# A change to a kernel

A Trainium2 kernel in raw Bass. Each change is traced through the code before it is run; then its result is given, and at the end why.

## The inputs

From the reference program:

~~~python
D_MODEL = 1024
BATCH = 1
SEQ = 256
DEPTH = 2
CHUNK = 64
Q_BLOCK = 128
NORM_EPS = 1e-6
D_RNN = D_MODEL
LRU_BLOCKS = 16
LRU_BLOCK_DIM = D_RNN // LRU_BLOCKS
CONV_WIDTH = 4
LRU_C = 8.0
DIFF_HEADS = 8
DIFF_HEAD_DIM = D_MODEL // DIFF_HEADS // 2
DIFF_WIDTH = DIFF_HEADS * 2 * DIFF_HEAD_DIM
SWA_Q_HEADS = 16
SWA_KV_HEADS = 2
SWA_HEAD_DIM = 64
SWA_GROUP = SWA_Q_HEADS // SWA_KV_HEADS
WINDOW = 128
WINDOW_CHUNKS = WINDOW // CHUNK
REL_BUCKETS = 32
REL_MAX_DISTANCE = 1024
N_ATTN_HEADS = DIFF_HEADS + SWA_Q_HEADS
N_BRANCHES = 3
PEER_HEADS = 8
PEER_N_KEYS = 128
PEER_N_EXPERTS = PEER_N_KEYS * PEER_N_KEYS
PEER_TOPK = 16
PEER_D_KEY = 256
PEER_HALF = PEER_D_KEY // 2
PEER_BLOCK = 128
SPLITS = (D_RNN, D_RNN, DIFF_WIDTH, DIFF_WIDTH, DIFF_WIDTH,
          SWA_Q_HEADS * SWA_HEAD_DIM, SWA_KV_HEADS * SWA_HEAD_DIM, SWA_KV_HEADS * SWA_HEAD_DIM)
D_IN_PROJ = sum(SPLITS)
kernel_name = "hybrid_lru_diffattn_swa_peer_block"
~~~

The reference program's inputs, by name, type and shape:

~~~text
x: float32 [1, 256, 1024]
rel_bias: float32 [32, 24]
final_norm_g: float32 [1024]
norm_mix_g: float32 [2, 1024]
w_in: float32 [2, 1024, 6400]
conv_w: float32 [2, 4, 1024]
conv_b: float32 [2, 1024]
lru_wx: float32 [2, 16, 64, 64]
lru_bx: float32 [2, 16, 64]
lru_wa: float32 [2, 16, 64, 64]
lru_ba: float32 [2, 16, 64]
lru_a_param: float32 [2, 1024]
diff_lambda: float32 [2, 4, 64]
diff_subln_g: float32 [2, 128]
swa_sinks: float32 [2, 16]
w_gate: float32 [2, 1024, 3072]
b_gate: float32 [2, 3072]
w_branch: float32 [2, 3, 1024, 1024]
w_out: float32 [2, 1024, 1024]
norm_ffn_g: float32 [2, 1024]
peer_wq: float32 [2, 1024, 2048]
peer_subkeys: float32 [2, 8, 2, 128, 128]
peer_u: float32 [2, 16384, 1024]
peer_v: float32 [2, 16384, 1024]
~~~

## The kernel

This version passes the check below. Parts that the changes do not touch are left out, as marked.

~~~python
import concourse.bass as bass
from concourse import mybir
from contextlib import ExitStack
import numpy as np
F32 = mybir.dt.float32
F32R = mybir.dt.float32r
U32 = mybir.dt.uint32
I32 = mybir.dt.int32
BF16 = mybir.dt.bfloat16
ALU = mybir.AluOpType
ACT = mybir.ActivationFunctionType
AX = mybir.AxisListType.X
P = 128
DEPTH = 2
# ... lines 15 to 24 left out
TOPK = 16
PEER_HEADS = 8
KEYS = 128
# ... lines 28 to 36 left out
N_WQ = 16
N_U = KEYS
N_V = KEYS
T_LRUX, T_LRUG, T_DQ, T_DK, T_DV, T_SQ, T_SK, T_SV = 0, 8, 16, 24, 32, 40, 48, 49
MIX_BLOCKS = N_IN + N_GATE + N_BRANCH + N_OUT
# ... lines 42 to 48 stand in the diff
OWN_PICKS = P // LANE_GROUPS
RING = 4
def block_of(n):
    j = n % OWN_PICKS
    return 66 + j * 55 // (OWN_PICKS - 1) if n >= OWN_PICKS else j * 61 // (OWN_PICKS - 1)
N_REL = 384
N_BIAS = HEADS_DIFF + HEADS_SWA
CAND_N = [TOPK // (i + 1) for i in range(TOPK)]
CAND_OFF = [sum(CAND_N[:i]) for i in range(TOPK)]
N_CAND = sum(CAND_N)
PAIR_RANKS = sum(n > 1 for n in CAND_N)
ROUND_HEADS = (4, 4, 8)
N_ROUNDS = len(ROUND_HEADS)
ROUND_UNIT = [sum(ROUND_HEADS[:r]) for r in range(N_ROUNDS)]
BUILD_BLOCKS, SOFT_BLOCKS = 2, 2
ROUND_AT = [6 * ROUND_UNIT[r] + (BUILD_BLOCKS + SOFT_BLOCKS) * r for r in range(N_ROUNDS)]
def spread(ap, dim, n):
    shape = list(ap.shape)
    shape[dim] = n
    return ap.to_broadcast(shape)
class Flag:
    def __init__(self, sem):
        self.sem, self.base = sem, 0
# ... lines 72 to 75 left out
        self.eng, self.sem = eng, sem
        self.base, self.turn, self.per, self.n = 0, None, 0, 0
# ... lines 78 to 85 left out
        self.base, self.turn, self.per, self.n = self.base + self.n, turn, per, 0
    def leave(self, turns):
        assert self.n == self.per, (self.n, self.per)
        self.base, self.turn, self.n = self.base + turns * self.per, None, 0
# ... lines 90 to 97 left out
def trunk(nc, stream, u_rows, ffn_g, vecs, cst, rel_bias, bucket_onehot, lam_consts, final_g, diff_lambda, sinks,
          lru_w, subkeys, x_in, out):
    top = ExitStack()
    def sb(stack, name, shape, dt=F32):
        return stack.enter_context(nc.sbuf_tensor(name, shape, dt))
    with top:
        def sem(name):
            return top.enter_context(nc.semaphore(name))
        flags, place = [], Place()
        def flag(name, mix=0, peer=0):
            f = Flag(sem(name))
            flags.append((f, mix, peer))
            return f
# ... lines 111 to 114 left out
        x = sb(top, "x", [P, TT, D])
        consts = sb(top, "consts", [P, N_CST])
        vecs_sb = sb(top, "vecs_sb", [P, DEPTH, N_VEC])
        raw = sb(top, "raw", [P, 2, 2, D])
        w_hi = sb(top, "w_hi", [P, 4, 512], F32R)
        w_lo = sb(top, "w_lo", [P, 4, 512], F32R)
        h_hi = sb(top, "h_hi", [P, DC, SEQ], F32R)
        h_lo = sb(top, "h_lo", [P, DC, SEQ], F32R)
        a_hi = sb(top, "a_hi", [P, 2, SEQ], F32R)
        a_lo = sb(top, "a_lo", [P, 2, SEQ], F32R)
        ss = sb(top, "ss", [P, TT, 2])
        ms = sb(top, "ms", [P, TT])
# ... lines 127 to 133 stand in the diff
        tdram = nc.dram_tensor("rel_line", (N_BIAS, N_REL), F32, kind="Internal").ap()
        hankel = nc.dram_tensor("rel_hankel", (N_BIAS, P, SEQ), F32, kind="Internal").ap()
        feat_dram = [nc.dram_tensor(f"feat{l}", (P, N_FEAT, P), BF16, kind="Internal").ap() for l in range(DEPTH)]
        spread_w = [nc.dram_tensor(f"spread_w{l}", (P, KEYS, P), F32, kind="Internal").ap() for l in range(DEPTH)]
        raw_in = [sem(f"raw_in{i}") for i in range(4)]
        w_hi_done, w_parts, w_used = sem("w_hi_done"), sem("w_parts"), sem("w_used")
        s_act, s_dve, s_top = sem("s_act"), sem("s_dve"), sem("s_top")
# ... lines 141 to 143 left out
        up_read = flag("up_read", N_IN + N_GATE + N_BRANCH, N_WQ + N_U)
        a_hi_done, a_parts = flag("a_hi_done", N_OUT, N_V), flag("a_parts", N_OUT, N_V)
        sq_done, ms_done, rstd_done = flag("sq_done", 2 * TT, 2 * TT), flag("ms_done", TT, TT), flag("rstd_done", TT, TT)
        diag_done, tp_done = flag("diag_done", TT, TT), flag("tp_done", DC, DC)
        h_hi_done, h_done = flag("h_hi_done", DC, DC), flag("h_done", DC, DC)
        acc_done, x_done = flag("acc_done", 2 * TT, 2 * TT), flag("x_done", 2 * TT, 2 * TT)
        small_in = flag("small_in", 4 * 16)
        lam_sum, lam_exp, lam_done = flag("lam_sum", 1), flag("lam_exp", 1), flag("lam_done", 1)
        conv_done, lru_mm, lru_sig = flag("conv_done", DC), flag("lru_mm", DC), flag("lru_sig", DC)
        lru_xg, lru_exp, lru_u = flag("lru_xg", DC), flag("lru_exp", DC), flag("lru_u", DC)
        lru_sqrt, lru_done, lru_out = flag("lru_sqrt", DC), flag("lru_done", 1), flag("lru_out", DC)
        vt_done, vt_read = flag("vt_done", 1), flag("vt_read", 1)
        vn_read = flag("vn_read", 4)
        sk_turned = flag("sk_turned", 4 * 16)
        hank_in = [flag(f"hank_in{i}", 8 * 16) for i in range(2)]
        masked, sink_in = flag("masked", 16), flag("sink_in", HEADS_DIFF)
        scored, ttr_done = flag("scored", 64), flag("ttr_done", 64)
        exp_done, attn_done = flag("exp_done", 32), flag("attn_done", 32)
        pt_done, pt_read, pv_done, pv_read = flag("pt_done", 32), flag("pt_read", 32), flag("pv_done", 32), flag("pv_read", 32)
        on_sum, on_pow, on_done, ot_done, ot_read = flag("on_sum", 1), flag("on_pow", 1), flag("on_done", 2), flag("ot_done", 4), flag("ot_read", 4)
        o_hi_done, o_parts, gate_done = flag("o_hi_done", 8), flag("o_parts", 12), flag("gate_done", 4)
        mix_done = flag("mix_done", 1)
        keys_in = flag("keys_in", 0, 16)
        sc_done, sc_read = flag("sc_done", 0, 8), flag("sc_read", 0, 8)
        lists_in, lists_top, lists_out = flag("lists_in", 0, 16), flag("lists_top", 0, 16), flag("lists_out", 0, 2 * N_ROUNDS)
        cand_done, cand_in, cand_top = flag("cand_done", 0, N_ROUNDS), flag("cand_in", 0, TT * PEER_HEADS + N_ROUNDS), flag("cand_top", 0, TT * PEER_HEADS)
        soft_in, soft_out, routed = flag("soft_in", 0, N_ROUNDS), flag("soft_out", 0, N_ROUNDS), flag("routed", 0, 1)
        zeros_set, cleared = sem("zeros_set"), flag("cleared", 16 * 16)
        mass_done, scattered = flag("mass_done", 0, N_ROUNDS - 1), flag("scattered", 0, 16 * P)
        spread_in = [flag(f"spread_in{i}", 0, 8 * 16) for i in range(2)]
        spread_done = flag("spread_done", 0, 16)
        rt_done, picks_in = flag("rt_done", 0, 2), flag("picks_in", 0, 1)
# ... lines 176 to 181 stand in the diff
        row_used, own_gelu = flag("row_used", 0, 2 * OWN_PICKS), flag("own_gelu", 0, 1)
        def load_pairs(sp, first, end):
            def load(p, slot):
                g = p + place.first // 2
# ... lines 186 to 280 left out
        def norm_pool(pool):
            for t in range(TT):
                pool.wait_ge(ms_done.sem, ms_done.base + t + 1)
                pool.tensor_tensor(rstd[:, t:t + 1], ms[:, t:t + 1], halfpow[:, 0:1], ALU.pow).then_inc(rstd_done.sem, 1)
        def norm_diag(dve, diag):
            for t in range(TT):
                norm_rstd(dve, t)
                dve.tensor_scalar(diag[:, t, :], ident, rstd[:, t:t + 1], None, ALU.mult).then_inc(diag_done.sem, 1)
# ... lines 289 to 297 left out
        def norm_pe(pe, diag, place_of):
            def turn(c, t):
                at = P * place_of[t]
                return pe.matmul(bank[2 + c % 6][:, at:at + P], x[:, t, P * c:P * c + P], diag[:, t, :], start=True, stop=True)
# ... lines 302 to 316 left out
        def add_to_x(dve, acc):
            for t in range(TT):
                for k in range(2):
                    part = x[:, t, 512 * k:512 * k + 512]
                    dve.wait_ge(acc_done.sem, acc_done.base + 2 * t + k + 1)
                    dve.tensor_tensor(part, part, acc[2 * t + k][:, :], ALU.add).then_inc(x_done.sem, 1)
        def one(ap):
            return ap.rearrange("p o s -> p (o s)")
        with ExitStack() as part:
            sb(part, "below", [P, N_IN, SEQ])
            onehot_sb = sb(part, "onehot_sb", [32, N_REL])
            rel_sb = sb(part, "rel_sb", [32, N_BIAS])
            line_sb = sb(part, "line_sb", [N_BIAS, N_REL])
# ... lines 330 to 335 left out
            def start_scalar(act):
                act.dma_start(rel_sb[:], rel_bias).then_inc(rel_in, 16)
                act.dma_start(onehot_sb[:], bucket_onehot).then_inc(rel_in, 16)
                act.dma_start(consts[:], cst[:, 0:N_CST]).then_inc(const_in, 16)
# ... lines 340 to 360 left out
        with ExitStack() as part:
            proj = sb(part, "proj", [P, N_IN, SEQ])
            gates = sb(part, "gates", [P, N_GATE, SEQ])
            o_hi = sb(part, "o_hi", [P, N_BRANCH, SEQ], F32R)
            o_lo = sb(part, "o_lo", [P, N_BRANCH, SEQ], F32R)
            mix = sb(part, "mix", [P, DC, SEQ])
            o_own = sb(part, "o_own", [P, TT, D])
            v_swa = sb(part, "v_swa", [P, TT, P])
            hank = sb(part, "hank", [P, 2, 2, SEQ])
            pr = sb(part, "pr", [P, 2, 784])
            small = sb(part, "small", [P, 128])
            lru_st = sb(part, "lru_st", [P, 2, 2, P])
# ... lines 373 to 405 left out
            def mix_sync(sp, layer):
                if layer:
                    wait_x(sp, False, 1, 1)
                sp.dma_start(hank[:, 0, 0, :], spread(diff_lambda[layer:layer + 1], 0, P)).then_inc(small_in.sem, 16)
                sp.dma_start(nsink, spread(sinks[layer:layer + 1], 0, P)).then_inc(small_in.sem, 16)
                sp.dma_start(lam_c, spread(lam_consts[layer:layer + 1], 0, P)).then_inc(small_in.sem, 16)
# ... lines 412 to 432 left out
                at = PAIRS_SPLIT(0)
                load_pairs(sp, 26, at)
                for m in range(-1, 16):
                    if m + 3 < 16:
                        sp.wait_ge(ttr_done.sem, ttr_done.base + 4 * (m + 2))
# ... lines 438 to 441 left out
                            for side in range(2):
                                sp.dma_start(skd[64 * side:64 * side + 64, g, :], proj[64 * g:64 * g + 64, T_SK, :]).then_inc(sk_turned.sem, 16)
                    if m >= 0:
                        load_pairs(sp, at, PAIRS_SPLIT(m + 1))
# ... lines 446 to 452 stand in the diff
                        pool.memset(hank[0:64, s, 0, 192:256], MASKED).then_inc(masked.sem, 1)
                        continue
                    if i >= 1:
                        pool.wait_ge(sink_in.sem, sink_in.base + i)
                    pool.memset(hank[0:64, s, :, 192:256], MASKED)
                    pool.memset(hank[64:128, s, :, 64:128], MASKED).then_inc(masked.sem, 1)
                    pool.wait_ge(masked.sem, masked.base + m + 1)
                    if i >= 2:
                        pool.wait_ge(exp_done.sem, exp_done.base + 2 * (m - 1))
# ... lines 462 to 473 stand in the diff
                vec = vecs_sb[:, layer, :]
                norm_squares(act, layer == 0, mix)
                if layer == 0:
# ... lines 477 to 495 left out
                table_of(act, ch, ACT.Gelu_apprx_tanh)
                project(T_LRUG, 8, ACT.Gelu_apprx_tanh, False)
# ... lines 498 to 553 left out
                def exps(m, t):
# ... lines 555 to 558 left out
                    act.wait_ge(ttr_done.sem, ttr_done.base + 4 * m + 2 * t + 2)
# ... lines 560 to 639 left out
            def mix_vector(dve, ch, layer):
# ... lines 641 to 740 left out
                def logits(m):
# ... lines 742 to 747 left out
                    for t in range(TT):
                        lo, hi = keys_of(swa, t)
                        f = 0 if t else P
                        for c in range(2):
                            at = 2 * t + c
                            dve.wait_ge(scored.sem, scored.base + 4 * m + 3 + c)
                            dve.tensor_tensor_reduce(out=prob(s, t)[:, c, lo:hi], in0=bank[2 + 2 * s + c][:, P * t + lo:P * t + hi],
                                                     in1=hank[:, s, c if swa else 0, lo + f:hi + f], scale=-SCALE,
                                                     scalar=nsink[:, 2 * (m - HEADS_DIFF) + c:2 * (m - HEADS_DIFF) + c + 1] if swa else 3e38,
                                                     op0=ALU.add, op1=ALU.min, accum_out=nmax[s][:, at:at + 1]).then_inc(ttr_done.sem, 1)
# ... lines 758 to 820 left out
                for k in range(8, 16):
# ... lines 822 to 824 left out
                    if k in (8, 9):
                        dve.wait_ge(on_pow.sem, on_pow.base + 1)
                        half = slice(8 * (k - 8), 8 * (k - 8) + 8)
                        dve.tensor_tensor(on[:, half, :], on[:, half, :], spread(orstd[:, half].rearrange("p (a o) -> p a o", o=1), 2, P), ALU.mult).then_inc(on_done.sem, 1)
# ... lines 829 to 860 left out
            def mix_tensor(pe, layer):
# ... lines 862 to 877 left out
                def scores(m):
# ... lines 879 to 881 left out
                    if m >= 2:
                        pe.wait_ge(ttr_done.sem, ttr_done.base + 4 * (m - 1))
# ... lines 884 to 890 left out
                def transpose_p(m):
                    s, swa = m % 2, m >= HEADS_DIFF
                    for t in range(TT):
# ... lines 894 to 896 left out
                        for c in range(2 if swa else 1):
                            for kt in range(t + 1):
                                at = P * (2 * c + kt)
                                ins = pe.transpose(bank[6 + t][:, at:at + P], prob(s, t)[:, c, P * kt:P * kt + P], ident)
# ... lines 901 to 967 left out
                down_block(pe, B_OUT, B_OUT % 4, 0, bank[2:6], True, MIX_COLS)
                blocks_loop(pe, B_OUT + 1, N_OUT - 2, lambda k, blk, ring, n, i: down_block(pe, blk, ring, k + 1, bank[2:6], False, MIX_COLS))
                down_last(pe, MIX_BLOCKS - 1, (MIX_BLOCKS - 1) % 4, N_OUT - 1, bank[2:6], MIX_COLS)
        with ExitStack() as part:
# ... lines 972 to 980 stand in the diff
            turned = sb(part, "turned", [P, N_FEAT, P], BF16)
            square = sb(part, "square", [P, 4 * 256])
            square_of = square[:].bitcast(BF16).rearrange("p (i n) -> p i n", i=4)
            mass = sb(part, "mass", [P, PEER_HEADS, TOPK])
            cell_at = sb(part, "cell_at", [P, PEER_HEADS, TOPK], U32)
# ... lines 986 to 995 stand in the diff
            lists = hot[:, 0, :, 0:2, :]
            again = hot[:, 1, 0, 0:2, :]
            FREE = 114
            whole_A = A[:].rearrange("p a b -> p (a b)")
            end_A = KEYS * N_DENSE
            junk = whole_A[:, 0:8 * SEQ].rearrange("p (a b) -> p a b", b=SEQ)
            keys_t = whole_A[:, end_A - 80 * P:end_A - 64 * P].rearrange("p (a k) -> p a k", k=KEYS)
            score = whole_A[:, end_A - 64 * P:end_A - 32 * P].rearrange("p (a k) -> p a k", k=KEYS)
            q_t = whole_A[:, end_A - 32 * P:end_A].rearrange("p (a s) -> p a s", s=SEQ)
            flat = whole_A[:, FREE * N_DENSE:end_A]
# ... lines 1006 to 1011 left out
            cand, cand_i = scratch(UNITS, N_CAND), scratch(UNITS, N_CAND)
            hit = scratch(TOPK, N_CAND)
            s16, i16 = scratch(2 * UNITS, TOPK), scratch(2 * UNITS, TOPK)
            sel_s, sel_i = scratch(UNITS, TOPK), scratch(UNITS, TOPK)
            B_U, B_V = N_WQ, N_WQ + N_U
            spread_tile = [h_hi[:, 4 * i:4 * i + 4, :].rearrange("p c s -> p (c s)").bitcast(F32).rearrange("p (k t) -> p k t", t=P) for i in range(2)]
            stream_rows = stream.rearrange("n b p c -> (n b p) c")
            def first_row_v(layer):
                return (layer * 2 * LAYER_PAIRS + MIX_BLOCKS + B_V) * P
            def peer_gpsimd(pool, layer):
                cells = spread_w[layer].rearrange("a b (t o) -> (a b t) o", o=1)
                def fetch_row(n):
                    i, values = n % RING, n // OWN_PICKS
                    if n >= RING:
                        pool.wait_ge(row_used.sem, row_used.base + n - RING + 1)
                    pool.indirect_dma_start(row[:, i, :], None, stream_rows if values else u_rows,
                                            bass.IndirectOffsetOnAxis(ap=lane_at[:, values, n % OWN_PICKS:n % OWN_PICKS + 1], axis=0)).then_inc(row_in[i].sem, 16)
                pool.wait_ge(cleared.sem, cleared.base)
                for h in range(PEER_HEADS):
                    if h in ROUND_UNIT:
                        pool.wait_ge(mass_done.sem, mass_done.base + ROUND_UNIT.index(h) + 1)
                    if h:
                        pool.wait_ge(scattered.sem, scattered.base + 16 * TOPK * h)
# ... lines 1035 to 1050 stand in the diff
                        pool.wait_ge(spread_done.sem, spread_done.base + i - 1)
                        fetch(i)
                        i += 1
                    fetch_row(n)
                for i in range(i, 16):
                    pool.wait_ge(spread_done.sem, spread_done.base + i - 1)
                    fetch(i)
# ... lines 1058 to 1063 stand in the diff
                else:
                    load_pairs(sp, 2, PEER_BLOCKS // 2 - 8)
                    sp.wait_ge(g_done.sem, g_done.base + N_GROUPS + 2)
                    sp.dma_start(g_all, spread(final_g, 0, P)).then_inc(gain_in, 16)
# ... lines 1068 to 1074 left out
            def end_vector(dve):
                dve.wait_ge(gain_in, 16)
                for t in range(TT):
                    norm_rstd(dve, t)
                    for k in range(2):
                        cols = slice(512 * k, 512 * k + 512)
                        dve.scalar_tensor_tensor(out=x[:, t, cols], in0=x[:, t, cols], scalar=rstd[:, t:t + 1], in1=g_all[:, cols],
                                                 op0=ALU.mult, op1=ALU.mult).then_inc(out_done, 1)
            def peer_scalar(act, ch, layer):
# ... lines 1084 to 1099 left out
                def lists_from_top(r, u):
# ... lines 1101 to 1103 left out
                    return act.activation(i16[:, 2 * u:2 * u + 2, :], best_at[:, s, :, :], ACT.Copy)
# ... lines 1105 to 1110 left out
                table_of(act, ch, ACT.Gelu_apprx_tanh)
                def read_gelu(k, ring):
                    act.wait_ge(w_used, used(k + B_U))
                    act.activation(one(A[:, bass.ds(k, 1), :]), bank[ring % 2][:, 0:N_DENSE], ACT.Gelu_apprx_tanh).then_inc(up_read.sem, 1)
                def plain(first, count):
                    blocks_loop(act, B_U + first, count, lambda k, blk, ring, n, i: (split_hi(act, blk + 1, (ring + 1) % 4), read_gelu(k + first, ring)))
                for r in range(N_ROUNDS):
                    heads = ROUND_HEADS[r]
                    at = ROUND_AT[r]
                    build = at + 2 * heads
                    pick = build + BUILD_BLOCKS
                    end = pick + 4 * heads
                    plain(at, 2)
                    for k in range(at + 2, pick):
                        ring, u = (B_U + k) % 4, (k - at - 2) // 2
                        split_hi(act, B_U + k + 1, (ring + 1) % 4)
                        if (k - at) % 2 == 0 and u < heads:
# ... lines 1128 to 1132 left out
                        if k == pick - 1:
                            act.wait_ge(cand_done.sem, cand_done.base + r + 1)
                            act.activation(lists[:, 0, 0, 0:N_CAND], cand[:, 0, :], ACT.Copy).then_inc(cand_in.sem, 1)
                        read_gelu(k, ring)
                    with act.Fori(0, heads - 1) as n:
                        for i in range(4):
                            k, ring = n * 4 + (pick + i), (B_U + pick + i) % 4
                            split_hi(act, k + (B_U + 1), (ring + 1) % 4)
                            if i == 3:
                                act.wait_ge(cand_top.sem, cand_top.base + n + (ROUND_UNIT[r] + 1))
                                act.activation(one(sel_s[:, bass.ds(n, 1), :]), best[:, 0, 0, :], ACT.Copy)
                                act.activation(lists[:, 0, 0, 0:N_CAND], one(cand[:, bass.ds(n + 1, 1), :]), ACT.Copy).then_inc(cand_in.sem, 1)
                            read_gelu(k, ring)
                    plain(end - 4, 4)
# ... lines 1147 to 1154 left out
                    split_hi(act, B_U + end + 2, (B_U + end + 2) % 4)
                    act.wait_ge(soft_in.sem, soft_in.base + r + 1)
                    act.activation(sel_s[:, 0:heads, :], sel_s[:, 0:heads, :], ACT.Exp).then_inc(soft_out.sem, 1)
                    table_of(act, ch, ACT.Gelu_apprx_tanh)
# ... lines 1159 to 1170 stand in the diff
                act.wait_ge(lanes_in.sem, lanes_in.base + 2 * LANE_GROUPS * 16)
                act.dma_start(turned[:], feat_dram[layer].rearrange("(s q) f k -> (q f) s k", q=16)).then_inc(feat_in.sem, 16)
                plain(FREE + 7, N_U - FREE - 10)
                def weighted_hot(g, s):
# ... lines 1175 to 1181 left out
                plain(N_U - 3, 1)
                weighted_hot(1, 1)
                plain(N_U - 2, 2)
# ... lines 1185 to 1194 left out
                def eights(first, end):
                    with act.Fori(0, end - first) as n:
                        for i in range(8):
                            if i == 7:
                                act.wait_ge(spread_done.sem, n + (spread_done.base + first + 2))
# ... lines 1200 to 1206 stand in the diff
                    split_hi(act, PEER_BLOCKS, PEER_BLOCKS % 4)
# ... lines 1208 to 1214 stand in the diff
                norm_lo(dve, vec[:, V_FFNG:V_FFNG + DC])
                split_half(dve, 1, 1, 1)
                ahead = lambda k, blk, ring, n, i: split_lo(dve, blk + 1, (ring + 1) % 4)
                blocks_loop(dve, 1, N_WQ - 1, ahead)
                def best_lists(r, behind_first):
                    dve.sem_clear(s_top)
                    for u in range(ROUND_HEADS[r]):
# ... lines 1222 to 1226 left out
                        at = [best_at[:, s, c, :] for c in range(2)]
# ... lines 1228 to 1230 left out
                        for c in range(2):
                            dve.max(big[c][:, 0:8], val[c]).then_inc(s_top, 1)
                        half(1)
                        for c in range(2):
                            dve.wait_ge(s_top, done + 1 + c)
                            dve.max_index(at[c][:, 0:8], big[c][:, 0:8], val[c])
                            dve.match_replace(rest[c], big[c][:, 0:8], val[c], TAKEN).then_inc(s_top, 1)
                        half(2)
                        for c in range(2):
                            dve.wait_ge(s_top, done + 3 + c)
                            dve.max(big[c][:, 8:16], rest[c]).then_inc(s_top, 1)
                        half(3)
                        for c in range(2):
                            dve.wait_ge(s_top, done + 5 + c)
                            ins = dve.max_index(at[c][:, 8:16], big[c][:, 8:16], rest[c])
# ... lines 1246 to 1250 left out
                def candidates(r):
                    heads = ROUND_HEADS[r]
                    at = B_U + ROUND_AT[r] + 2 * heads + 1
                    split_half(dve, at, at % 4, 0)
                    dve.wait_ge(lists_out.sem, lists_out.base + 2 * r + 2)
                    for i in range(PAIR_RANKS + 1):
                        m = CAND_N[i] if i < PAIR_RANKS else TOPK - PAIR_RANKS
                        o = CAND_OFF[i]
                        if i < PAIR_RANKS:
                            s1, s2 = spread(s_pair[:, 0:heads, 0, i:i + 1], 2, m), s_pair[:, 0:heads, 1, 0:m]
                            i1, i2 = spread(i_pair[:, 0:heads, 0, i:i + 1], 2, m), i_pair[:, 0:heads, 1, 0:m]
                        else:
                            s1, s2 = s_pair[:, 0:heads, 0, i:TOPK], spread(s_pair[:, 0:heads, 1, 0:1], 2, m)
                            i1, i2 = i_pair[:, 0:heads, 0, i:TOPK], spread(i_pair[:, 0:heads, 1, 0:1], 2, m)
                        dve.tensor_tensor(cand[:, 0:heads, o:o + m], s1, s2, ALU.add)
                        ins = dve.scalar_tensor_tensor(out=cand_i[:, 0:heads, o:o + m], in0=i1, scalar=float(KEYS), in1=i2, op0=ALU.mult, op1=ALU.add)
                        if i == PAIR_RANKS:
                            ins.then_inc(cand_done.sem, 1)
                        elif i in (1, 3, 5):
                            j = (i + 1) // 2
                            split_half(dve, at + j // 2, (at + j // 2) % 4, j % 2)
                def best_candidates(r):
# ... lines 1273 to 1275 left out
                    val, rest, big, at = lists[:, 0, 0, 0:N_CAND], again[:, 0, 0:N_CAND], best[:, 0, 0, :], best_at[:, 0, 0, :]
                    with dve.Fori(0, heads) as n:
                        dve.sem_clear(s_top)
# ... lines 1279 to 1281 left out
                        dve.max(big[:, 0:8], val).then_inc(s_top, 1)
                        half(1)
                        dve.wait_ge(s_top, 1)
                        dve.max_index(at[:, 0:8], big[:, 0:8], val)
                        dve.match_replace(rest, big[:, 0:8], val, TAKEN).then_inc(s_top, 1)
                        half(2)
                        dve.wait_ge(s_top, 2)
                        dve.max(big[:, 8:16], rest).then_inc(s_top, 1)
                        half(3)
                        dve.wait_ge(s_top, 3)
# ... lines 1292 to 1301 stand in the diff
                        dve.tensor_tensor(hit, hit, spread(cand_i[:, bass.ds(n, 1), :], 1, TOPK), ALU.mult).then_inc(s_top, 1)
                        half(7)
                        dve.wait_ge(s_top, 6)
                        dve.tensor_reduce(one(sel_i[:, bass.ds(n, 1), :]), hit, AX, ALU.add)
                    dve.drain()
                def soft_terms(r):
                    heads = ROUND_HEADS[r]
                    dve.wait_ge(cand_in.sem, cand_in.base + ROUND_UNIT[r] + heads + r + 1)
                    soft_max, soft_sum = best[:].rearrange("p a b c -> p (a b c)")[:, 0:heads], best_f[:, 0:heads]
                    ch(dve.tensor_copy(soft_max, sel_s[:, 0:heads, 0:1].rearrange("p u o -> p (u o)")))
                    dve.tensor_tensor(sel_s[:, 0:heads, :], sel_s[:, 0:heads, :], spread(soft_max.rearrange("p (u o) -> p u o", o=1), 2, TOPK), ALU.subtract).then_inc(soft_in.sem, 1)
                    return soft_sum
                def soft_weights(r, soft_sum, out_w):
# ... lines 1315 to 1318 left out
                    return dve.tensor_tensor(out_w, exps, spread(soft_sum.rearrange("p (u o) -> p u o", o=1), 2, TOPK), ALU.mult)
                def repeat_own():
                    dve.wait_ge(rep_mm.sem, rep_mm.base + 1)
                    dve.wait_ge(gain_row_in.sem, gain_row_in.base + 16)
                    for k in range(2):
                        cols = slice(512 * k, 512 * k + 512)
                        ins = dve.tensor_tensor(h_rep[:, cols], row[:, 0, cols], bank[4 + k][:, :], ALU.mult)
                    ins.then_inc(rep_done.sem, 1)
# ... lines 1327 to 1333 stand in the diff
                    ch(dve.tensor_copy(key, num))
                    ch(dve.tensor_scalar(code, code, float(KEYS), float(first_row_v(layer)), ALU.mult, ALU.add))
                    dve.scalar_tensor_tensor(out=lane_at[:, 1, :], in0=key, scalar=float(1 - KEYS * KEYS), in1=code, op0=ALU.mult, op1=ALU.add).then_inc(lanes_done.sem, 1)
                def masses(r):
                    if r == 0:
                        repeat_own()
                    if r >= 0:
                        soft_weights(r, best_f[:, 0:ROUND_HEADS[r]], mass[:, ROUND_UNIT[r]:ROUND_UNIT[r + 1], :]).then_inc(mass_done.sem, 1)
                for r in range(N_ROUNDS):
# ... lines 1343 to 1350 left out
                    if r < N_ROUNDS - 1:
                        mine = slice(ROUND_UNIT[r], ROUND_UNIT[r + 1])
                        dve.tensor_scalar(cell_at[:, mine, :], sel_i[:, 0:ROUND_HEADS[r], :], float(P), consts[:, C_ROW:C_ROW + 1], ALU.mult, ALU.add)
# ... lines 1354 to 1357 left out
                ch(dve.tensor_copy(whole, sel_i2))
                ch(dve.tensor_scalar(whole, whole, 7, None, ALU.logical_shift_right))
                ch(dve.tensor_copy(picks[:, 0, :], whole))
                half(2)
                ch(dve.scalar_tensor_tensor(out=picks[:, 1, :], in0=picks[:, 0, :], scalar=-float(KEYS), in1=sel_i2, op0=ALU.mult, op1=ALU.add))
                half(3)
                soft_weights(N_ROUNDS - 1, soft_sum, picks[:, 2, :].rearrange("p (h k) -> p h k", h=PEER_HEADS)).then_inc(routed.sem, 1)
                dve.memset(feats[:, 3:N_FEAT, :], 1.0)
                ch(dve.tensor_scalar(feats[:, 0, :], picks[:, 1, :], -float(KEYS // 2), None, ALU.add))
                ch(dve.tensor_tensor(picks[:, 1, :], feats[:, 0, :], feats[:, 0, :], ALU.mult))
                ch(dve.tensor_copy(feats[:, 1, :], picks[:, 1, :]))
                dve.tensor_tensor(feats[:, 2, :], picks[:, 1, :], feats[:, 1, :], ALU.subtract).then_inc(feat_done.sem, 1)
                for j in range(4, 16):
                    half(j)
                for i in range(2):
# ... lines 1373 to 1379 stand in the diff
                def weigh(g, s):
                    dve.wait_ge(g_done.sem, g_done.base + g + 3)
                    a = A[:, :, bass.ds(g * 4, 4)]
                    dve.tensor_tensor(a, a, bank[2 + s][:, :].rearrange("p (k j) -> p j k", k=4), ALU.mult).then_inc(g_read.sem, 1)
                for b in range(B_U + FREE + 1, B_V + 1):
                    split_lo(dve, b, b % 4)
                    if b == B_V - 5:
                        dve.wait_ge(picks_in.sem, picks_in.base + 1)
# ... lines 1388 to 1393 stand in the diff
                    plain_hot(n * 2 + 2, 0)
                    weigh(n * 2 + 1, 1)
                    plain_hot(n * 2 + 3, 1)
                weigh(N_GROUPS - 2, 0)
# ... lines 1398 to 1403 left out
                def wait_row(n):
                    dve.wait_ge(row_in[n % RING].sem, row_in[n % RING].base + 16 * (n // RING + 1))
                def row_dot(j):
                    wait_row(j)
                    row_j = row[:, j % RING, :]
                    dve.scalar_tensor_tensor(out=row_j, in0=row_j, scalar=1.0, in1=h_rep[:], op0=ALU.mult, op1=ALU.mult, accum_out=dots[:, j:j + 1]).then_inc(row_used.sem, 1)
                def row_add(j):
                    n = OWN_PICKS + j
# ... lines 1412 to 1414 left out
                    dve.scalar_tensor_tensor(out=own, in0=row[:, n % RING, :], scalar=dots[:, j:j + 1], in1=own, op0=ALU.mult, op1=ALU.add).then_inc(row_used.sem, 1)
# ... lines 1416 to 1418 left out
                ch(dve.tensor_scalar(turn_own, iota, consts[:, C_LANE:C_LANE + 1], None, ALU.is_equal))
                for k in range(N_V - 1):
                    if k % 8 == 3 and k < 120:
                        spread_product((k + 5) // 8)
                    split_lo(dve, B_V + k + 1, (k + 1) % 4)
# ... lines 1424 to 1430 stand in the diff
                        if k == block_of(OWN_PICKS + j):
                            row_add(j)
                if layer + 1 < DEPTH:
                    split_lo(dve, PEER_BLOCKS, PEER_BLOCKS % 4)
                add_to_x(dve, bank[4:8])
            def peer_tensor(pe, layer):
# ... lines 1437 to 1452 left out
                pe.wait_ge(rep_scaled.sem, rep_scaled.base + 1)
                pe.wait_ge(sc_read.sem, sc_read.base + 4)
                for k in range(2):
                    ins = pe.matmul(bank[4 + k][:, :], turn_own, x[:, 1, 512 * k:512 * k + 512], start=True, stop=True)
                ins.then_inc(rep_mm.sem, 1)
                blocks_loop(pe, B_U, FREE, up_dense)
                pe.wait_ge(routed.sem, routed.base + 1)
                pe.wait_ge(rep_done.sem, rep_done.base + 1)
                for i in range(2):
                    pe.transpose(bank[4 + i][:, 0:P], picks[:, 2 * i, :], ident).then_inc(rt_done.sem, 1)
                blocks_loop(pe, B_U + FREE, N_U - FREE - 4, up_dense)
# ... lines 1464 to 1472 left out
                pe.wait_ge(feat_in.sem, feat_in.base + 2 * 16)
# ... lines 1474 to 1487 left out
                down_block(pe, B_V, 0, 0, bank[4:8], True, PEER_COLS)
                blocks_loop(pe, B_V + 1, N_V - 2, lambda k, blk, ring, n, i: down_block(pe, blk, ring, k + 1, bank[4:8], False, PEER_COLS))
                pe.wait_ge(row_used.sem, row_used.base + 2 * OWN_PICKS)
                for k in range(2):
                    pe.matmul(bank[6 + k][:, :], turn_own, own[:, 512 * k:512 * k + 512], start=False, stop=False)
# ... lines 1493 to 1545 left out
def buckets():
    rel = np.arange(N_REL) - (SEQ - 1)
    n = np.abs(rel)
    large = 8 + (np.log(np.maximum(n, 1).astype(np.float32) / 8) / np.float32(np.log(128.0)) * 8).astype(np.int32)
    bucket = np.where(rel > 0, 16, 0) + np.where(n < 8, n, np.minimum(large, 15))
    return (bucket[None, :] == np.arange(32)[:, None]).astype(np.float32)
def constants():
    c = np.zeros((P, N_CST_ALL), np.float32)
    c[:, C_ID:C_ID + P] = np.eye(P)
    c[:, C_IOTA:C_IOTA + P] = np.arange(P)
    c[:, C_ROW] = np.arange(P)
    c[:, C_LANE] = np.arange(P) % N_OWN
    c[:, C_REP:C_REP + P] = c[:, C_ROW:C_ROW + 1] == c[:, C_LANE][None, :]
    j = np.arange(KEYS) - KEYS // 2
    top = bf16_bits((j * j).astype(np.float32))
    rest = bf16_bits((j * j).astype(np.float32) - (top.astype(np.uint32) << 16).view(np.float32))
    by_feat = np.zeros((N_FEAT, KEYS), np.uint16)
    by_feat[0], by_feat[1:3], by_feat[3], by_feat[4] = bf16_bits((-2 * j).astype(np.float32)), bf16_bits(np.ones(KEYS, np.float32)), top, rest
    square = np.zeros((4, 4, N_FEAT, 4, 4, KEYS), np.uint16)
# ... lines 1565 to 1571 stand in the diff
def kernel(**inputs):
    import math
    import concourse.bacc as _bacc
    from concourse.bass_utils import run_bass_kernel_spmd as _run
    a = {k: np.asarray(v) for k, v in inputs.items()}
    def up(w):
        return np.ascontiguousarray(w.reshape(DC, P, -1, P).transpose(2, 1, 0, 3)).reshape(-1, P, D)
    blocks = []
    for l in range(DEPTH):
        w_in = up(a["w_in"][l])
        w_in[T_DV:T_DV + 8] = a["w_in"][l][:, P * T_DV:P * (T_DV + 8)].reshape(DC, P, D)
        blocks += [w_in, up(a["w_gate"][l])] + [up(a["w_branch"][l, b]) for b in BRANCHES]
        blocks += [a["w_out"][l].reshape(DC, P, D), up(a["peer_wq"][l])]
        u = a["peer_u"][l].reshape(P, KEYS, DC, P)
        blocks.append(u.transpose(1, 3, 2, 0).reshape(KEYS, P, D))
        blocks.append(a["peer_v"][l].reshape(P, KEYS, D).transpose(1, 0, 2))
    stream = np.concatenate(blocks).reshape(DEPTH * LAYER_PAIRS, 2, P, D)
    def cols(v):
        return v.reshape(DEPTH, -1, P).transpose(0, 2, 1)
    vecs = np.concatenate([cols(a[n]) for n in ("norm_mix_g", "conv_w", "conv_b", "lru_bx", "lru_ba", "lru_a_param", "b_gate",
                                                "norm_ffn_g", "diff_subln_g")], axis=2)
    lru = np.stack([a["lru_wx"], a["lru_wa"]], axis=3)
    lru = lru.reshape(DEPTH, DC, 2, 64, 2, 64).transpose(0, 2, 3, 1, 4, 5).reshape(DEPTH, P, DC, 2, 64)
    subk = a["peer_subkeys"].reshape(DEPTH, 2 * PEER_HEADS, KEYS, P).transpose(0, 3, 1, 2)
    init = [0.8 - 0.6 * math.exp(-0.3 * l) for l in range(DEPTH)]
    arrays = {
        "stream": stream, "u_rows": a["peer_u"].reshape(-1, D), "ffn_g": a["norm_ffn_g"], "vecs": vecs, "cst": constants(), "rel_bias": a["rel_bias"], "bucket_onehot": buckets(),
        "lam_consts": np.array([[i, 1.0 - i] for i in init], np.float32), "final_g": a["final_norm_g"].reshape(1, D),
        "diff_lambda": a["diff_lambda"].reshape(DEPTH, -1), "sinks": a["swa_sinks"], "lru_w": lru, "subkeys": subk,
        "x_in": a["x"].reshape(SEQ, D),
    }
    arrays = {k: np.ascontiguousarray(v) for k, v in arrays.items()}
# ... lines 1604 to 1608 left out
    return r.results[0]["out"].reshape(1, SEQ, D)
~~~

## The check

Each version is built for the chip and then run in the instruction-level simulator with its race detector on. The run must end, and the outputs must be finite and agree with the reference within bounds. A version can fail by a data race, a semaphore race, a deadlock, NaN or inf, wrong values, a read of memory that it has not written, or a refusal by the build. The simulator fills memory that was never written with NaN and refuses most reads of bytes that still belong to an earlier tile.

## Change 1, to the kernel above

~~~diff
--- before.py
+++ after.py
@@ -42,7 +42,7 @@
 PEER_BLOCKS = N_WQ + N_U + N_V
 LAYER_PAIRS = (MIX_BLOCKS + PEER_BLOCKS) // 2
 V_MIXG, V_CONVW, V_CONVB, V_BX, V_BA, V_APAR, V_BGATE, V_FFNG, V_SUBLN, N_VEC = 0, 8, 40, 48, 56, 64, 72, 96, 104, 105
-C_ID, C_IOTA, C_ROW, C_REP, C_LANE, N_CST, C_SQUARE, N_CST_ALL = 0, 128, 256, 257, 385, 386, 386, 1410
+C_ID, C_IOTA, C_ROW, C_LANE, N_CST, C_SQUARE, C_REP, N_CST_ALL = 0, 128, 256, 257, 258, 258, 1282, 1410
 N_FEAT = 8
 N_DENSE = SEQ - N_OWN
 LANE_GROUPS = P // N_OWN
@@ -127,7 +127,7 @@
         rstd = sb(top, "rstd", [P, TT])
         warm = sb(top, "warm", [P, 1])
         halfpow = sb(top, "halfpow", [P, 16])
-        zeros = sb(top, "zeros", [P, 128])
+        zeros = sb(top, "zeros", [P, 512])
         bank = [top.enter_context(nc.psum_tensor(f"bank{i}", [P, 512], F32)) for i in range(8)]
         ident = consts[:, C_ID:C_ID + P]
         iota = consts[:, C_IOTA:C_IOTA + P]
@@ -176,6 +176,7 @@
         feat_done, feat_out, feat_in = flag("feat_done", 0, 1), flag("feat_out", 0, 16), flag("feat_in", 0, 2 * 16)
         dist_done, hot_act, hot_done = flag("dist_done", 0, N_GROUPS), flag("hot_act", 0, N_GROUPS), flag("hot_done", 0, N_GROUPS)
         g_done, g_read = flag("g_done", 0, N_GROUPS), flag("g_read", 0, N_GROUPS)
+        own_in = flag("own_in", 0, 16)
         gain_row_in, rep_scaled, rep_mm, rep_done = flag("gain_row_in", 0, 16), flag("rep_scaled", 0, 1), flag("rep_mm", 0, 1), flag("rep_done", 0, 1)
         lanes_in, lanes_done = flag("lanes_in", 0, 2 * LANE_GROUPS * 16), flag("lanes_done", 0, 1)
         row_in = [flag(f"row_in{i}", 0, 2 * OWN_PICKS // RING * 16) for i in range(RING)]
@@ -446,7 +447,14 @@
                         at = PAIRS_SPLIT(m + 1)
                 load_pairs(sp, at, MIX_BLOCKS // 2 + 2)
             def mix_gpsimd(pool, layer):
+                if layer == 0:
+                    pool.memset(zeros[:], 0.0).then_inc(zeros_set, 1)
+                    pool.wait_ge(zeros_set, 1)
                 for m in range(16):
+                    if m:
+                        pool.wait_ge(ttr_done.sem, ttr_done.base + 4 * m)
+                    pool.dma_start(spread_w[layer][8 * m:8 * m + 8].rearrange("e (a b) t -> (e a) (b t)", a=16).rearrange("p (n f) -> p n f", f=512),
+                                   spread(zeros[:].rearrange("p (n f) -> p n f", n=1), 1, 2)).then_inc(cleared.sem, 16)
                     i, s = m - HEADS_DIFF, m % 2
                     pool.wait_ge(hank_in[s].sem, hank_in[s].base + 16 * (m // 2 + 1))
                     if i < 0:
@@ -462,12 +470,6 @@
                     ns = nsink[:, 2 * i:2 * i + 2].rearrange("p (c o) -> p c o", o=1)
                     pool.tensor_copy(prob(s, 0)[:, :, P:P + 1], ns)
                     pool.tensor_copy(prob(s, 1)[:, :, 2 * P:2 * P + 1], ns).then_inc(sink_in.sem, 1)
-                if layer == 0:
-                    pool.memset(zeros[:], 0.0).then_inc(zeros_set, 1)
-                    pool.wait_ge(zeros_set, 1)
-                for i in range(16):
-                    pool.dma_start(spread_w[layer][8 * i:8 * i + 8].rearrange("e (a b) t -> (e a) (b t)", a=16).rearrange("p (n f) -> p n f", f=128),
-                                   spread(zeros[:].rearrange("p (n f) -> p n f", n=1), 1, 8)).then_inc(cleared.sem, 16)
                 pool.wait_ge(on_sum.sem, on_sum.base + 1)
                 pool.tensor_tensor(orstd, oss, halfpow[:, 0:16], ALU.pow).then_inc(on_pow.sem, 1)
             def mix_scalar(act, ch, layer):
@@ -972,9 +974,6 @@
             A = sb(part, "A", [P, KEYS, N_DENSE])
             row = sb(part, "row", [P, RING, D])
             h_rep = sb(part, "h_rep", [P, D])
-            lane = sb(part, "lane", [P, 2, OWN_PICKS])
-            lane_at = sb(part, "lane_at", [P, 2, OWN_PICKS], U32)
-            dots = sb(part, "dots", [P, OWN_PICKS])
             picks = sb(part, "picks", [P, 3, P])
             picks_t = sb(part, "picks_t", [P, 2, P])
             feats = sb(part, "feats", [P, N_FEAT, P], BF16)
@@ -986,10 +985,13 @@
             hot = sb(part, "hot", [P, 2, 2, 4, P])
             best = sb(part, "best", [P, 2, 2, TOPK])
             best_at = sb(part, "best_at", [P, 2, 2, TOPK], U32)
-            best_f = sb(part, "best_f", [P, TOPK])
+            best_f = feats[:, N_FEAT - 1, 0:2 * TOPK].bitcast(F32)
             diag_peer = picks[:, 0:2, :]
             g_all, own = [hot[:].rearrange("p a b c d -> p (a b c d)")[:, D * i:D * i + D] for i in range(2)]
             turn_own = picks[:, 2, :]
+            lane_at = picks[:, 0, 0:2 * OWN_PICKS].bitcast(U32).rearrange("p (i n) -> p i n", i=2)
+            lane = picks[:, 1, 0:2 * OWN_PICKS].rearrange("p (i n) -> p i n", i=2)
+            dots = picks[:, 0, 2 * OWN_PICKS:3 * OWN_PICKS]
             own_at = turned[:, 0:2, :].rearrange("p a b -> p (a b)").bitcast(F32)
             first_of = best_at[:].rearrange("p a b c -> p (a b c)")[:, 0:OWN_PICKS].bitcast(I32)
             whole = feats[:, 0:2, :].rearrange("p a b -> p (a b)").bitcast(I32)
@@ -1035,16 +1037,16 @@
                     for r in range(TOPK):
                         pool.indirect_dma_start(cells, bass.IndirectOffsetOnAxis(ap=cell_at[:, h, r:r + 1], axis=0), mass[:, h, r:r + 1], None,
                                                 compute_op=ALU.add).then_inc(scattered.sem, 16)
-                pool.wait_ge(lanes_done.sem, lanes_done.base + 1)
-                pool.wait_ge(rep_done.sem, rep_done.base + 1)
-                for n in range(RING):
-                    fetch_row(n)
                 pool.wait_ge(scattered.sem, scattered.base + 16 * P)
                 pool.wait_ge(up_read.sem, up_read.base + 2 + B_V)
                 def fetch(i):
                     pool.dma_start(spread_tile[i % 2], spread_w[layer][:, 8 * i:8 * i + 8, :]).then_inc(spread_in[i % 2].sem, 16)
                 fetch(0)
                 fetch(1)
+                pool.wait_ge(lanes_done.sem, lanes_done.base + 1)
+                pool.wait_ge(rep_done.sem, rep_done.base + 1)
+                for n in range(RING):
+                    fetch_row(n)
                 i = 2
                 for n in range(RING, 2 * OWN_PICKS):
                     if i < 16 and 8 * i - 21 <= block_of(n - RING):
@@ -1058,6 +1060,7 @@
             def peer_sync(sp, layer):
                 wait_x(sp, False, 1, 1)
                 sp.dma_start(keys_t, subkeys[layer]).then_inc(keys_in.sem, 16)
+                sp.dma_start(square[:, 0:P], cst[:, C_REP:C_REP + P]).then_inc(own_in.sem, 16)
                 sp.dma_start(row[:, 0, :], spread(ffn_g[layer:layer + 1], 0, P)).then_inc(gain_row_in.sem, 16)
                 if layer + 1 < DEPTH:
                     load_pairs(sp, 2, PEER_BLOCKS // 2 + 2)
@@ -1159,12 +1162,12 @@
                     read_gelu(end + 1, (B_U + end + 1) % 4)
                     plain(end + 2, (ROUND_AT[r + 1] if r + 1 < N_ROUNDS else FREE) - end - 2)
                 act.wait_ge(routed.sem, routed.base + 1)
+                plain(FREE, 4)
+                act.wait_ge(feat_done.sem, feat_done.base + 1)
                 for g in range(LANE_GROUPS):
                     for i, kept in enumerate((own_at, picks[:, 2, :])):
                         act.dma_start(lane[N_OWN * g:N_OWN * g + N_OWN, i, :], kept[0:N_OWN, OWN_PICKS * g:OWN_PICKS * g + OWN_PICKS]).then_inc(lanes_in.sem, 16)
-                plain(FREE, 4)
-                act.wait_ge(feat_done.sem, feat_done.base + 1)
-                act.dma_start(square[:], cst[:, C_SQUARE:N_CST_ALL]).then_inc(feat_in.sem, 16)
+                act.dma_start(square[:], cst[:, C_SQUARE:C_REP]).then_inc(feat_in.sem, 16)
                 act.dma_start(feat_dram[layer], feats[:]).then_inc(feat_out.sem, 16)
                 plain(FREE + 4, 3)
                 act.wait_ge(feat_out.sem, feat_out.base + 16)
@@ -1200,7 +1203,7 @@
                             ahead(n * 8 + (8 * first + i), n * 8 + (B_V + 8 * first + i), i % 4, n, i)
                 eights(0, 8)
                 act.wait_ge(row_used.sem, row_used.base + OWN_PICKS)
-                act.activation(dots[:], dots[:], ACT.Gelu_apprx_tanh).then_inc(own_gelu.sem, 1)
+                act.activation(dots, dots, ACT.Gelu_apprx_tanh).then_inc(own_gelu.sem, 1)
                 eights(8, 15)
                 blocks_loop(act, B_V + 120, 7, lambda k, blk, ring, n, i: ahead(k + 120, blk, ring, n, i))
                 if layer + 1 < DEPTH:
@@ -1208,7 +1211,8 @@
             def peer_vector(dve, ch, layer):
                 vec = vecs_sb[:, layer, :]
                 norm_diag(dve, diag_peer)
-                dve.tensor_scalar(turn_own, consts[:, C_REP:C_REP + P], rstd[:, 1:2], None, ALU.mult).then_inc(rep_scaled.sem, 1)
+                dve.wait_ge(own_in.sem, own_in.base + 16)
+                dve.tensor_scalar(turn_own, square[:, 0:P], rstd[:, 1:2], None, ALU.mult).then_inc(rep_scaled.sem, 1)
                 dve.memset(a_hi[:, :, 0:N_OWN].bitcast(F32), 0.0)
                 dve.memset(a_lo[:, :, 0:N_OWN].bitcast(F32), 0.0)
                 split_half(dve, 1, 1, 0)
@@ -1292,10 +1296,10 @@
                         dve.max_index(at[:, 8:16], big[:, 8:16], rest).then_inc(cand_top.sem, 1)
                         half(4)
                         dve.wait_ge(cand_top.sem, cand_top.base + n + (before + 1))
-                        dve.tensor_copy(best_f[:], at).then_inc(s_top, 1)
+                        dve.tensor_copy(best_f, at).then_inc(s_top, 1)
                         half(5)
                         dve.wait_ge(s_top, 4)
-                        dve.tensor_tensor(hit, spread(best_f[:].rearrange("p (k o) -> p k o", o=1), 2, N_CAND),
+                        dve.tensor_tensor(hit, spread(best_f.rearrange("p (k o) -> p k o", o=1), 2, N_CAND),
                                           spread(iota[:, 0:N_CAND].rearrange("p (o c) -> p o c", o=1), 1, TOPK), ALU.is_equal).then_inc(s_top, 1)
                         half(6)
                         dve.wait_ge(s_top, 5)
@@ -1327,7 +1331,7 @@
                 def lane_rows():
                     dve.wait_ge(lanes_in.sem, lanes_in.base + 2 * LANE_GROUPS * 16)
                     code = lane[:, 0, :]
-                    num, key = first_of, dots[:]
+                    num, key = first_of, dots
                     ch(dve.tensor_copy(num, code))
                     dve.tensor_scalar(lane_at[:, 0, :], code, float(layer * KEYS * KEYS), None, ALU.add)
                     ch(dve.tensor_scalar(num, num, 7, None, ALU.logical_shift_right))
@@ -1373,7 +1377,6 @@
                     dve.wait_ge(rt_done.sem, rt_done.base + i + 1)
                     ins = dve.tensor_copy(picks_t[:, i, :], bank[4 + i][:, 0:P])
                 ins.then_inc(picks_in.sem, 1)
-                lane_rows()
                 def plain_hot(g, s):
                     dve.tensor_tensor(hot[:, s, 0, :, :], spread(iota.rearrange("p (o k) -> p o k", o=1), 1, 4),
                                       spread(picks_t[:, 0, bass.ds(g * 4 + N_OWN, 4)].rearrange("p (k o) -> p k o", o=1), 2, KEYS), ALU.is_equal).then_inc(hot_done.sem, 1)
@@ -1388,6 +1391,8 @@
                         plain_hot(0, 0)
                     if b == B_V - 4:
                         plain_hot(1, 1)
+                    if b == B_V - 2:
+                        lane_rows()
                 dve.wait_ge(up_read.sem, up_read.base + 2 + B_V)
                 with dve.Fori(0, N_GROUPS // 2 - 1) as n:
                     weigh(n * 2, 0)
@@ -1424,7 +1429,7 @@
                     part_lo(dve, src, k + 1, (k + 1) % 2, N_DENSE)
                     if k == block_of(OWN_PICKS):
                         dve.wait_ge(own_gelu.sem, own_gelu.base + 1)
-                        ch(dve.tensor_tensor(dots[:], dots[:], lane[:, 1, :], ALU.mult))
+                        ch(dve.tensor_tensor(dots, dots, lane[:, 1, :], ALU.mult))
                     for j in range(OWN_PICKS):
                         if k == block_of(j):
                             row_dot(j)
@@ -1565,7 +1570,7 @@
     for i in range(4):
         for t in range(4):
             square[i, t, :, i, t, :] = by_feat
-    c[:, C_SQUARE:N_CST_ALL] = square.reshape(P, 16 * KEYS).view(np.float32)
+    c[:, C_SQUARE:C_REP] = square.reshape(P, 16 * KEYS).view(np.float32)
     return c
 def bf16_bits(v):
     return (v.view(np.uint32) >> 16).astype(np.uint16)
~~~

### Trace

1. Hunks in diff order.
- Column constants: `C_REP` moves behind the square table, `N_CST` goes 386→258, `C_SQUARE` 258, `N_CST_ALL` stays 1410.
- `zeros` goes from 128 to 512 columns.
- New flag `own_in` (16 per peer layer).
- `mix_gpsimd`: the memset moves ahead of the head loop and the 16 clearing DMAs move into it, paced by `ttr_done`; pattern 2×512 instead of 8×128.
- `lane`, `lane_at`, `dots` lose their tensors and become views of `picks`; `best_f` becomes a view of `feats` row 7.
- `peer_gpsimd`: spread fetches 0 and 1 go before the first four row fetches.
- `peer_sync`: new load of C_REP into `square[:, 0:P]`.
- `peer_scalar`: the lane DMAs move behind `plain(FREE, 4)` and the `feat_done` wait; the square load ends at C_REP.
- `peer_vector`: waits `own_in`, reads `square`; `lane_rows()` moves to `b == B_V - 2`.
- Host: the square slice ends at `C_REP`.

2. Columns: ident 0–127, iota 128–255, ROW 256, LANE 257, so 258 resident. Square is 258+1024=1282, which matches `square` [P,1024]. REP is 1282+128=1410. `c[:, C_REP:...]` is computed from ROW and LANE, which are filled on the lines before it. The resident load `cst[:, 0:N_CST]` is 258 wide on both sides. The numbers agree.

3. Clearing pattern: `spread_w[layer][8m:8m+8]` is 8×128×128. With a=16, b=8 it becomes (128, 1024), then [128, 2, 512]. The source is [P,1,512] spread to [P,2,512]. Sixteen trips cover rows 0–127. `zeros_set` is waited on before the first DMA in layer 0, and `zeros` is not written again in printed code. The increments still total 16×16=256, and the peer side waits for the full total through `cleared.base`. No intermediate count is used.

4. Can the new wait in `mix_gpsimd` close a cycle? At m=1 Pool waits for ttr_done 4, head 0's four reductions. Those need `masked` 1, given in trip 0. At m=9 it waits for 36, head 8; head 8's mask is issued in trip 8. At m=15 it waits for 60, head 14. The sink copy of trip m-1 needs exps of earlier heads only. Head m's reductions need Pool's trip m, which needs only heads up to m-1, issued earlier on Vector. `scores(m)` waits for 4(m-1). All edges point backwards, so Pool loses run-ahead and nothing stalls for ever.

5. Who writes `square[:, 0:P]` before Vector reads it? The sync queue's `own_in` DMA, followed by `dve.wait_ge(own_in.sem, own_in.base + 16)`. One DMA of 16 on this flag per layer means one full count. Does it land on mix memory still in use? The bytes correspond roughly to `pr`/`small`/`lru_st`. `wait_x` precedes it, as it precedes the `keys_t` and `row` loads, and x is updated only after the output matmuls that follow attention. The body of `wait_x` is left out. The later load of the whole `square` is issued after `feat_done`, which Vector gives long after reading it. That closes the write-after-read.

6. `lane` is `picks[:, 1, 0:2*OWN_PICKS]`. The last use of picks row 1 is `dve.tensor_tensor(feats[:, 2, :], picks[:, 1, :], feats[:, 1, :], ALU.subtract).then_inc(feat_done.sem, 1)`. The lane DMAs now follow `act.wait_ge(feat_done.sem, feat_done.base + 1)`, so the move covers exactly the new alias. Their sources are `own_at` in `turned` and picks row 2. `turned` is reloaded only after `lanes_in`; row 2 is rewritten as `turn_own` only after `lane_rows` has waited for `lanes_in`. The transposes read rows 0 and 2, not 1.

7. `lane_at` and `dots` sit in picks row 0, which PE transposes. Vector waits for `rt_done` 1 and 2 before its copies, and `lane_rows` comes later in Vector order. So PE has finished reading. `key = dots` is written by `ch(...)` and read before row_dot reuses it. U32 against F32 is a 4-byte bitcast. The ranges are 0–2n and 2n–3n for n=OWN_PICKS. LANE_GROUPS = P // N_OWN makes OWN_PICKS equal N_OWN; 16 gives 48 of 128 columns. Row 0 is not used again until the next layer's `diag_peer`; the row DMAs reading `lane_at` have by then been waited for through `row_in`.

8. `best_f` lies in feats row 7, 32 bf16 = 16 floats. The memset of rows 3–7 to 1.0 comes after the last `soft_weights`, which reads `soft_sum` on the same queue. Nothing writes `best_f` after it, so the feature DMA sees ones. `whole` uses rows 0–1 only. The previous layer's feats DMA was waited for by `feat_out`.

9. Could Pool's new order hang? Fetch 0 waits for scatters and for all up blocks' `up_read`. Does any up block need a row? Row use begins in the V loop; `lane_rows` needs `lanes_in` from Act only, and Act issued those after FREE+4. Vector's up blocks need neither `row_in` nor `spread_in`. Then `lanes_done` and `rep_done` arrive and four rows are fetched; `rep_done` still guards `row[:, 0, :]`. Later spread fetches keep their waits. It only delays rows.

10. Space. N_OWN is left out; 16 is tried. Top, after: 8192+1032+840+16384+16384+16384+4096+100+2048 = 65460. Peer: 122880+16384+4096+1536+1024+2048+2048+4096+512+512+8192+256+256 = 163840. Together 229300, against 229376 for 224 KiB: 76 bytes free. Before, it was 64436+164224 = 228660. The Trainium skill's SBUF page gives about 208 KiB after the descriptor scratch, yet the passing total already exceeds 212992 at N_OWN 16 or 32, so this build evidently has more. Does allocation rounding break it? Rounding to 16 bytes adds about 44, leaving 32. Rounding to 32 adds about 140, which would overflow by 64. The Trainium skill does not say what rounding applies. With N_OWN 32 there would be about 8 KiB more. The question stays open; the small savings, `best_f`'s 64 bytes included, look like trimming that just fits.

11. Weighing: every aliased view is ordered, by `feat_done`, `rt_done` or `lanes_in`. No cycle was found in the two Pool changes, and the values are unchanged. The riskiest new access is the lane DMA into picks row 1, closed by the `feat_done` wait now ahead of it. The remaining danger is a build refusal for lack of SBUF. The forecast is a pass.

Verdict before the run: it passes the check (chance of passing: 71 in 100).

### Result

The version was refused by the build.

~~~text
AssertionError: ran out of SBUF while allocating tensor best_at (dt.uint32[128, 2, 2, 16]); need 256B, have 32B (base=229312, top=229344)
  line 1612, in kernel: trunk(nc, *args, out)
  line 987, in trunk: best_at = sb(part, "best_at", [P, 2, 2, TOPK], U32)
  line 102, in sb: return stack.enter_context(nc.sbuf_tensor(name, shape, dt))
~~~

## Trying a fix

The build stops at `best_at`: it needs 256 bytes, but from base 229312 to top 229344 only 32 remain, so 224 are missing. Step 10 left the space question open; its total of 229300 already included `best_at`, so it undercounts. The extra bytes are likely rounding and left-out allocations. By the printed shapes `zeros` grows by 1536 bytes, `consts` gives back 512 and the four removed tensors give back 384, a net growth of 640 before rounding. The `zeros` line sets the fault off. A repair must free at least 224 bytes. `best` holds 256 and can lie in `picks_t`, unused until Vector copies the transposed picks. `best_at` is left where it is: `first_of` is written in `lane_rows` while `picks_t` is live. Narrowing `zeros` would give up the 512-column clears.

~~~diff
--- before.py
+++ after.py
@@ -984,5 +984,5 @@
             cell_at = sb(part, "cell_at", [P, PEER_HEADS, TOPK], U32)
             hot = sb(part, "hot", [P, 2, 2, 4, P])
-            best = sb(part, "best", [P, 2, 2, TOPK])
+            best = picks_t[:, 0, 0:4 * TOPK].rearrange("p (a b c) -> p a b c", a=2, b=2)
             best_at = sb(part, "best_at", [P, 2, 2, TOPK], U32)
             best_f = feats[:, N_FEAT - 1, 0:2 * TOPK].bitcast(F32)
@@ -1312,5 +1312,5 @@
                     heads = ROUND_HEADS[r]
                     dve.wait_ge(cand_in.sem, cand_in.base + ROUND_UNIT[r] + heads + r + 1)
-                    soft_max, soft_sum = best[:].rearrange("p a b c -> p (a b c)")[:, 0:heads], best_f[:, 0:heads]
+                    soft_max, soft_sum = picks_t[:, 0, 0:heads], best_f[:, 0:heads]
                     ch(dve.tensor_copy(soft_max, sel_s[:, 0:heads, 0:1].rearrange("p u o -> p (u o)")))
                     dve.tensor_tensor(sel_s[:, 0:heads, :], sel_s[:, 0:heads, :], spread(soft_max.rearrange("p (u o) -> p u o", o=1), 2, TOPK), ALU.subtract).then_inc(soft_in.sem, 1)
~~~

With `best` gone, `best_at` should start at 229056 and end at 229312, 32 bytes under the top. `soft_terms` waits for the `cand_in` total before it reuses `best`, and the copy into `picks_t` comes later on Vector, behind `routed` and `rt_done`. The risks are a left-out later use of `best`, a left-out form that needs a tensor, and a fault in the change's other aliases that the refusal hid. A pass is more likely than not. Chance of passing: 73 in 100.

The patched version failed with a data race.

~~~text
RaceCondition: Single-core race (core 0)
WRITE(feats) without proper synchronization with prior op READ(feats) which is DVE instruction #1288, but this WRITE is only synchronized with DVE instructions through #1287.
Prior Instruction I-11501 : DVE TensorTensor wait:S[s_dve]>=164 out=[dt.float32@picks_set+256:[[384, 128], [1, 128]]] in=[dt.float32@A_set+27648:[[28672, 128], [1, 128]], dt.float32@feats_set+448:[[512, 128], [1, 8], [0, 16]]] op=AluOpType.mult  update:S[routed]++1
Current Instruction I-11502 : DVE Memset out=[dt.bfloat16@feats_set+384:[[1024, 128], [1, 640]]] mode=Const constant=16256 
~~~

### A second try, on top of the first

The first refusal is gone: `best_at` now fits and the build completes. A race that it hid now shows. The prior instruction is the last round's `soft_weights` product, which writes `picks` row 2, reads `soft_sum` in `feats` and raises `routed`. The current one is the memset of `feats` rows 3 to 7, 640 elements a partition. Row 7 holds `best_f` since the change's line `best_f = feats[:, N_FEAT - 1, 0:2 * TOPK].bitcast(F32)`; before, it was a tensor of its own. Step 8 relied on both being on one queue, but the memset is ordered only behind Vector's #1287, and the reader is #1288. The repair has to supply the reader's completion. `routed` already signals it, so a wait there suffices and `best_f` keeps its alias. Other new Vector reuses, of `best`, `lane` and `dots`, have printed waits between.

~~~diff
--- before.py
+++ after.py
@@ -1367,4 +1367,5 @@
                 half(3)
                 soft_weights(N_ROUNDS - 1, soft_sum, picks[:, 2, :].rearrange("p (h k) -> p h k", h=PEER_HEADS)).then_inc(routed.sem, 1)
+                dve.wait_ge(routed.sem, routed.base + 1)
                 dve.memset(feats[:, 3:N_FEAT, :], 1.0)
                 ch(dve.tensor_scalar(feats[:, 0, :], picks[:, 1, :], -float(KEYS // 2), None, ALU.add))
~~~

The wait asks for the one count that the product itself raises, so the memset can no longer overtake its read of `soft_sum`. It cannot deadlock, because the increment stands directly before it on Vector, and `routed` has one count per peer layer, already awaited by PE and Act as `routed.base + 1`. No space is added. What remains is a later hazard in the moved lane DMAs, the views of `picks` or left-out lines; a pass is likely. Chance of passing: 77 in 100.

The patched version passed the check.

The run confirms both repairs together for the check; the patched version was not run on a chip. The patch cures the space fault and gives up none of the change's clears. The added wait orders the `memset` behind the product. The first try's "give back 384" and "net growth of 640" are false: 28672 elements a partition in `A` make `N_DENSE` 224 and `OWN_PICKS` 32, hence 704 and 320.

## Why change 1 failed

A tensor is allocated only if its bytes fit below the top that the build sets. The rule comes from the first message, which leaves a shortage of 224 B.

The race message settles the size that the printed lines leave open. `A` has 28672 elements a partition, which over 128 keys gives 224 for `N_DENSE`, so `OWN_PICKS` is 32. `lane` and `lane_at` then free 256 B each, `dots` 128 B and `best_f` 64 B, 704 B in all. With +1536 B for `zeros` and −512 B for `consts`, the net growth is 320 B.

The failing version would end at 229568, so the earlier one ended at 229248 with 96 B free. The 96 is worked back from the message and is not a second measurement: 320 B of growth against 96 B of room leaves the 224 B short.

The second rule comes from the race message: the check does not take queue order on Vector as completion. A write over bytes that an earlier Vector instruction reads has to be ordered behind that instruction's completion. Before the change `best_f` was a separate tensor, and the `memset` touched none of its bytes.

On a chip. The build refuses this version, so no program exists and nothing reaches a chip.

The trace in hindsight. Step 10 went wrong in its size and in its conclusion. It tried 16 for `N_OWN`; the later message shows 32. With 32, the printed tensors come to 221108 B, or 221248 with rounding to 32 B, `best_at` included. The build's total would be 229568, so 8320 B are not explained by the printed allocations. A sum that came near the limit did so by accident of the wrong size. The limit was off too: the message gives a top of 229344, not 229376. The same size bears on step 5: with 32, `square` starts 8192 B lower in the peer part, and with 24 gate and 24 branch blocks its first 512 B fall in `v_swa`, not in `pr`/`small`/`lru_st`. The step also noted that rounding to 32 "would overflow by 64", yet took the trimming as a sign that it "just fits", and step 11 forecast a pass.

Step 8 closed the reuse of `best_f` by "the same queue" alone. The run after the first try refused exactly that. Step 11's "every aliased view is ordered" is false for the same view, since none of the three flags it names orders the `memset` behind the read of `soft_sum`.

To carry over. When a change enlarges a resident buffer in a nearly full SBUF and pays for it with small views, net the growth in bytes and compare it with the room that the earlier version left. If a size or an allocation is left out, the sum is open and is no ground for a pass. Each new view also inherits the writes to its host tensor: a later write over its bytes, even on the same engine, has to be ordered behind the completion of its last reader.
